# A change to a kernel

A Trainium2 kernel in Tile. Each change is traced through the code before it is run; then its result is given, and at the end why.

## The reference

~~~python
import jax, jax.numpy as jnp
from jax import lax
import numpy as np
D_MODEL = 1024
BATCH = 1
SEQ = 1024
DEPTH = 1
N_HEADS = 8
HEAD_DIM = 64
ATTN_WIDTH = N_HEADS * HEAD_DIM
IDX_HEADS = 8
IDX_DIM = 64
TOPK_MAX = 256
Q_BLOCK = 64
POOL_WIDTH = D_MODEL - ATTN_WIDTH
POOL_WINDOWS = (2, 4, 8, 16)
N_POOL_GROUPS = len(POOL_WINDOWS)
POOL_GROUP_DIM = POOL_WIDTH // N_POOL_GROUPS
D_FF = -(-8 * D_MODEL // (3 * 256)) * 256
ROPE_THETA = 10000.0
LN_EPS = 1e-5
ALPHA = (2.0 * DEPTH) ** 0.25
BETA = (8.0 * DEPTH) ** -0.25
N_MOD = 6
IN_SPLITS = (ATTN_WIDTH, ATTN_WIDTH, ATTN_WIDTH, POOL_WIDTH,
             IDX_HEADS * IDX_DIM, IDX_DIM, IDX_HEADS)
W_IN_COLS = sum(IN_SPLITS)
kernel_name = "hymba_dsa_pool_deepnorm_adaln"
def layer_norm(x, g, b):
    xf = x.astype(jnp.float32)
    mu = jnp.mean(xf, axis=-1, keepdims=True)
    var = jnp.mean(jnp.square(xf - mu), axis=-1, keepdims=True)
    y = (xf - mu) * lax.rsqrt(var + LN_EPS)
    return (y * g.astype(jnp.float32) + b.astype(jnp.float32)).astype(x.dtype)
def rope(x, pos):
    d = x.shape[-1]
    inv_freq = ROPE_THETA ** (-jnp.arange(0, d, 2, dtype=jnp.float32) / d)
    ang = pos[:, None] * inv_freq[None, :]
    cos = jnp.cos(ang)[None, :, None, :]
    sin = jnp.sin(ang)[None, :, None, :]
    xf = x.astype(jnp.float32)
    x1, x2 = jnp.split(xf, 2, axis=-1)
    out = jnp.concatenate([x1 * cos - x2 * sin, x2 * cos + x1 * sin], axis=-1)
    return out.astype(x.dtype)
def dsa_sparse_attention(q, k, v, iq, ik, iw):
    B, S = q.shape[0], q.shape[1]
    k_sel = min(TOPK_MAX, S // 4)
    nblk = S // Q_BLOCK
    pos_k = jnp.arange(S)
    ik_f = ik.astype(jnp.float32)
    def to_blocks(a):
        return a.reshape((B, nblk, Q_BLOCK) + a.shape[2:]).swapaxes(0, 1)
    def one_block(args):
        qb, iqb, iwb, t0 = args
        pos_q = t0 + jnp.arange(Q_BLOCK)
        causal = pos_k[None, :] <= pos_q[:, None]
        logits = jnp.einsum('bqhd,bsd->bqhs', iqb.astype(jnp.float32), ik_f) * (IDX_DIM ** -0.5)
        w = iwb.astype(jnp.float32) * (IDX_HEADS ** -0.5)
        score = jnp.einsum('bqh,bqhs->bqs', w, jax.nn.relu(logits))
        score = jnp.where(causal[None], score, -jnp.inf)
        _, idx = lax.top_k(score, k_sel)
        kg = jax.vmap(lambda kb, ib: kb[ib])(k, idx)
        vg = jax.vmap(lambda vb, ib: vb[ib])(v, idx)
        valid = idx <= pos_q[None, :, None]
        s = jnp.einsum('bqhd,bqkhd->bhqk', qb.astype(jnp.float32),
                       kg.astype(jnp.float32)) * (HEAD_DIM ** -0.5)
        s = jnp.where(valid[:, None], s, -jnp.inf)
        p = jax.nn.softmax(s, axis=-1)
        o = jnp.einsum('bhqk,bqkhd->bqhd', p, vg.astype(jnp.float32))
        return o.astype(q.dtype)
    starts = jnp.arange(nblk, dtype=jnp.int32) * Q_BLOCK
    out = lax.map(one_block, (to_blocks(q), to_blocks(iq), to_blocks(iw), starts))
    return out.swapaxes(0, 1).reshape(B, S, N_HEADS * HEAD_DIM)
def causal_multiscale_pool(u):
    B, S = u.shape[0], u.shape[1]
    ug = u.reshape(B, S, N_POOL_GROUPS, POOL_GROUP_DIM).astype(jnp.float32)
    cs = jnp.concatenate([jnp.zeros((B, 1, N_POOL_GROUPS, POOL_GROUP_DIM), jnp.float32),
                          jnp.cumsum(ug, axis=1)], axis=1)
    t = jnp.arange(S)
    outs = []
    for g, win in enumerate(POOL_WINDOWS):
        start = jnp.maximum(t + 1 - win, 0)
        sums = cs[:, t + 1, g] - cs[:, start, g]
        cnt = (t + 1 - start).astype(jnp.float32)
        outs.append(sums / cnt[None, :, None])
    pooled = jnp.stack(outs, axis=2)
    return (pooled - ug).astype(u.dtype)
def hybrid_mixer(h, w_in, w_pool, pool_scale, w_o):
    B, S = h.shape[0], h.shape[1]
    proj = h @ w_in
    offs = list(np.cumsum(IN_SPLITS)[:-1])
    q, k, v, u, iq, ik, iw = jnp.split(proj, offs, axis=-1)
    pos = jnp.arange(S, dtype=jnp.float32)
    q = rope(q.reshape(B, S, N_HEADS, HEAD_DIM), pos)
    k = rope(k.reshape(B, S, N_HEADS, HEAD_DIM), pos)
    v = v.reshape(B, S, N_HEADS, HEAD_DIM)
    iq = rope(iq.reshape(B, S, IDX_HEADS, IDX_DIM), pos)
    ik = rope(ik[:, :, None, :], pos)[:, :, 0, :]
    attn = dsa_sparse_attention(q, k, v, iq, ik, iw)
    pooled = causal_multiscale_pool(u)
    pool_out = jnp.einsum('bsgc,gcd->bsgd', pooled, w_pool).reshape(B, S, POOL_WIDTH) * pool_scale
    return jnp.concatenate([attn, pool_out], axis=-1) @ w_o
def swiglu(h, w_gate, w_up, w_down):
    return (jax.nn.silu(h @ w_gate) * (h @ w_up)) @ w_down
def setup_inputs(seed: int = 0) -> dict:
    key = jax.random.key(seed)
    ks = jax.random.split(key, 16)
    f32 = jnp.float32
    x = jax.random.normal(ks[0], (BATCH, SEQ, D_MODEL), f32)
    c = jax.random.normal(ks[1], (BATCH, D_MODEL), f32)
    w_mod = jax.random.normal(ks[2], (DEPTH, D_MODEL, N_MOD * D_MODEL), f32) * (0.5 * D_MODEL ** -0.5)
    b_mod = 0.02 * jax.random.normal(ks[3], (DEPTH, N_MOD * D_MODEL), f32)
    col_scale = np.concatenate([
        np.full(ATTN_WIDTH, 1.0), np.full(ATTN_WIDTH, 1.0),
        np.full(ATTN_WIDTH, BETA), np.full(POOL_WIDTH, BETA),
        np.full(IDX_HEADS * IDX_DIM, 1.0), np.full(IDX_DIM, 1.0), np.full(IDX_HEADS, 1.0)
    ]).astype(np.float32) * (D_MODEL ** -0.5)
    w_in = jax.random.normal(ks[4], (DEPTH, D_MODEL, W_IN_COLS), f32) * jnp.asarray(col_scale)
    w_pool = jax.random.normal(ks[5], (DEPTH, N_POOL_GROUPS, POOL_GROUP_DIM, POOL_GROUP_DIM), f32) * (POOL_GROUP_DIM ** -0.5)
    pool_scale = 1.0 + 0.1 * jax.random.normal(ks[6], (DEPTH, POOL_WIDTH), f32)
    w_o = jax.random.normal(ks[7], (DEPTH, D_MODEL, D_MODEL), f32) * (BETA * D_MODEL ** -0.5)
    ln1_g = 1.0 + 0.02 * jax.random.normal(ks[8], (DEPTH, D_MODEL), f32)
    ln1_b = 0.02 * jax.random.normal(ks[9], (DEPTH, D_MODEL), f32)
    w_gate = jax.random.normal(ks[10], (DEPTH, D_MODEL, D_FF), f32) * (D_MODEL ** -0.5)
    w_up = jax.random.normal(ks[11], (DEPTH, D_MODEL, D_FF), f32) * (BETA * D_MODEL ** -0.5)
    w_down = jax.random.normal(ks[12], (DEPTH, D_FF, D_MODEL), f32) * (BETA * D_FF ** -0.5)
    ln2_g = 1.0 + 0.02 * jax.random.normal(ks[13], (DEPTH, D_MODEL), f32)
    ln2_b = 0.02 * jax.random.normal(ks[14], (DEPTH, D_MODEL), f32)
    return {"x": x, "c": c, "w_mod": w_mod, "b_mod": b_mod, "w_in": w_in,
            "w_pool": w_pool, "pool_scale": pool_scale, "w_o": w_o,
            "ln1_g": ln1_g, "ln1_b": ln1_b, "w_gate": w_gate, "w_up": w_up,
            "w_down": w_down, "ln2_g": ln2_g, "ln2_b": ln2_b}
def reference(x, c, w_mod, b_mod, w_in, w_pool, pool_scale, w_o,
              ln1_g, ln1_b, w_gate, w_up, w_down, ln2_g, ln2_b):
    for l in range(DEPTH):
        mod = jax.nn.silu(c) @ w_mod[l] + b_mod[l]
        shift1, scale1, gate1, shift2, scale2, gate2 = [m[:, None, :] for m in jnp.split(mod, N_MOD, axis=-1)]
        h = x * (1.0 + scale1) + shift1
        mix = hybrid_mixer(h, w_in[l], w_pool[l], pool_scale[l], w_o[l])
        x = layer_norm(ALPHA * x + gate1 * mix, ln1_g[l], ln1_b[l])
        h = x * (1.0 + scale2) + shift2
        ffn = swiglu(h, w_gate[l], w_up[l], w_down[l])
        x = layer_norm(ALPHA * x + gate2 * ffn, ln2_g[l], ln2_b[l])
    return x
_drawn_inputs = setup_inputs
def setup_inputs(seed=0):
    import zlib
    import numpy as np
    out = dict(_drawn_inputs(seed))
    spreads = {}
    factors = {'b_mod': 8.0,
     'pool_scale': 8.0,
     'ln1_g': 8.841,
     'ln1_b': 8.357,
     'ln2_g': 7.54,
     'ln2_b': 7.87}
    for name, (base, spread) in spreads.items():
        noise = np.random.default_rng([zlib.crc32(name.encode()), seed]).standard_normal(out[name].shape)
        drawn = base * np.exp(spread * noise) if base else spread * noise
        out[name] = __import__('jax').numpy.asarray(drawn.astype(out[name].dtype))
    for name, factor in factors.items():
        out[name] = (out[name] * factor).astype(out[name].dtype)
    return out
~~~

## The kernel

This version passes the check below. Parts that the changes do not touch are left out, as marked.

~~~python
import math
from contextlib import ExitStack
import numpy as np
import concourse.bass as bass
import concourse.tile as tile
from concourse import mybir
from concourse.masks import make_identity
from concourse._compat import with_exitstack
F32 = mybir.dt.float32
F32R = mybir.dt.float32r
I32 = mybir.dt.int32
I16 = mybir.dt.int16
# ... lines 13 to 16 left out
P = 128
S = 1024
D = 1024
NT = S // P
KT = D // P
# ... lines 22 to 24 left out
FF = 2816
NFP = FF // P // 2
ALPHA = 2.0 ** 0.25
# ... lines 28 to 37 left out
AHEAD_SMALL = 2
NORM = 2
NORM_SMALL = 2
STEP_ORDER = "SPNT"
COPY_N = 4
COPY_V = (0,)
START_A = 5
MODS = (8, 2)
Q_AT = ((1, 0), (2, 0))
WARM = 66
SLACK = {"V": 0.3, "A": 0.4}
SYNC = 0.06
# ... lines 50 to 61 stand in the diff
    GRAIN = 64
    def __init__(self):
        self.sbuf = [np.zeros(4096), np.full(4096, " "), np.zeros(4096), np.full(4096, " ")]
        self.psum, self.prev = {}, {}
        self.dma = 0.0
        self.fill = None
    def place(self, ap):
        if ap.name in self.prev or ap.name in self.psum:
            p = self.psum.setdefault(ap.name, [np.zeros(2), np.full(2, " "), np.zeros(2), np.full(2, " ")])
            o = ap.offset % 1024
            return p, slice(o // 512, (o + ap.shape[-1] - 1) // 512 + 1) if len(ap.shape) == 2 else slice(0, 2)
        rng = getattr(ap.tensor, "manual_sbuf_range", None)
        if rng is None:
            return None
        es = {F32: 4, F32R: 4, I32: 4}.get(ap.dtype, 2)
        dims = list(ap.ap)
        lo = ap.offset % dims[0][0] if dims[0][0] else ap.offset
        hi = lo
        for st, n in dims[1:]:
            if st < 0:
                lo += st * (n - 1)
            else:
                hi += st * (n - 1)
        g = self.GRAIN
        return self.sbuf, slice((rng[0] + es * lo) // g, (rng[0] + es * hi) // g + 1)
    def ready(self, q, outs, ins):
        t = 0.0
        for aps, kinds in ((outs, (0, 2)), (ins, (0,))):
            for ap in aps:
                if (p := self.place(ap)) is not None:
# ... lines 92 to 97 left out
    def done(self, q, outs, ins, t):
        for aps, k in ((ins, 2), (outs, 0)):
            for ap in aps:
                if (p := self.place(ap)) is not None:
                    p[0][k][p[1]] = np.maximum(p[0][k][p[1]], t) if k else t
                    p[0][k + 1][p[1]] = q
class Queue:
    def __init__(self, tc, eng, name, pinned, times):
        self.tc, self.eng, self.name, self.pinned, self.times, self.t = tc, eng, name, pinned, times, 0.0
    def cost(self, op, out, k):
# ... lines 108 to 110 left out
        if self.name == "T":
            return 0.107 if op == "transpose" else max(n, 60) / 2400
        if self.name == "A":
            return max(0.19, 0.05 + n * 0.00088) + (0.09 if "accum_out" in k else 0)
        if self.name == "G":
# ... lines 116 to 119 left out
    def __getattr__(self, op):
        f = getattr(self.eng, op)
        def call(*a, **k):
            tm = self.times
            aps = [x for x in list(a) + list(k.values()) if hasattr(x, "tensor")]
            outs = aps[:1] + ([k["accum_out"]] if "accum_out" in k else []) + ([a[-1]] if op == "tensor_tensor_reduce" else [])
            ins = aps[1:]
            if self.name == "S":
                at = tm.ready("S", outs, ins)
                tm.dma = max(tm.dma, at) + outs[0].nbytes() / 320e3
                tm.done("S", outs, ins, tm.dma + 2.0)
                return f(*a, **k)
            if tm.fill is not None:
                tm.fill(self, tm.ready(self.name, outs, ins))
            ins_ = f(*a, **k)
            if aps:
                at = max(self.t, tm.ready(self.name, outs, ins))
                self.t = at + self.cost(op, aps[0], k)
                tm.done(self.name, outs, ins, self.t)
            if self.name in self.pinned:
# ... lines 140 to 143 left out
def decoder_layer_kernel(
# ... lines 145 to 148 left out
    lncol_in, ln_in, wg_in, wup_in, wd_in, out,
):
    nc = tc.nc
    pinned, times = set(), Times()
    V, A, G, T, SP = (Queue(tc, e, n, pinned, times) for e, n in
                      ((nc.vector, "V"), (nc.scalar, "A"), (nc.gpsimd, "G"), (nc.tensor, "T"), (nc.sync, "S")))
    area, at = {}, (nc.sbuf_base + 31) // 32 * 32
    for nm_, words in (("H", 16384), ("K", 8192), ("V", 8192), ("W", 8192), ("X", 8640), ("C", 1280),
                       ("R", 3072), ("G", 1024), ("T", 2048)):
        area[nm_] = at
# ... lines 159 to 163 left out
    def buf(where, off, n, name, dt=F32):
        return nc.alloc_sbuf_tensor_at(f"{name}_{where}{off}", [P, n], dt, offset=area[where] + 4 * off).ap()
    n_ps = [0]
    ps_ring = {"ps1": [], "ps2": [], "ps3": []}
    def ps_tile(pool, tag, n, depth, nm):
        n_ps[0] += 1
        t = pool.tile([P, n], F32, tag=tag, name=f"{nm}_{n_ps[0]}")
# ... lines 171 to 174 left out
    def psA(nm="pa"):
        return ps_tile(ps1, "ps1", 512, 4, nm)
    def psB(nm="pb"):
        return ps_tile(ps2, "ps2", 1024, 2, nm)
    hT = [buf("H", k * 2048, 2048, "hT", F32R) for k in range(KT)]
    WS = [buf("W", k * 2048, 2048, "ws", F32R) for k in range(4)]
    RAW = [buf("R", i * 1024, 1024, "raw") for i in range(3)]
    GR = buf("G", 0, 1024, "gr")
# ... lines 183 to 213 left out
    def split(dst, raw, n, lo_eng=None):
        A.activation(dst[:, 0:n], raw, AF.Copy)
        (lo_eng or V).tensor_tensor(dst[:, n : 2 * n], raw, f_(dst[:, 0:n]), ALU.subtract)
    def load_w(dst, src, lo_eng=None):
# ... lines 218 to 226 left out
    SPLITS = ((0, 0), (0, 1), (1, 0))
# ... lines 228 to 242 left out
    for _ in range(WARM):
# ... lines 244 to 360 left out
    g2_d = tc.dram_tile([1, 1024], F32, name="g2_d")
# ... lines 362 to 468 left out
        for ps_, e, ks in ((ps_e, 0, kE), (ps_o, 1, kO)):
# ... lines 470 to 515 left out
    def bisect(tiles, cols, on_act):
# ... lines 517 to 525 left out
        w_ = lambda i: (i + 1) / 8
# ... lines 527 to 554 left out
        def search_a(bits, low):
            V.memset(cand, 0.5 - float(1 << (bits - 1)))
            for b in range(bits - 1, -1, -1):
# ... lines 558 to 562 left out
                half = float(1 << (b - 1)) if b > 0 else 1.0
# ... lines 564 to 590 left out
        for m, i in enumerate(tiles):
            n = P * (i + 1)
            sc = score(i)
            T1 = one(M, m)
# ... lines 595 to 624 left out
        st[0] = q.t
# ... lines 626 to 629 left out
    def fill(q, until):
        while True:
            todo = [st for st in streams if (st[1][0] == q.name and start(st) + st[1][1] <= until + SLACK.get(q.name, 0.0))
# ... lines 633 to 677 left out
        G.affine_select(dg, dg, pattern=[[-1, P]], compare_op=ALU.is_ge, fill=NEG, base=0, channel_multiplier=1)
# ... lines 679 to 781 left out
    for n_, (kind, a, b) in enumerate(groups):
# ... lines 783 to 863 left out
    def u_exp(u):
# ... lines 865 to 868 left out
        bias = cmask[:, 128:256] if i == 0 else cmask if i == 1 else score(i)
        o_ = []
        cols = stat_cols(4)
        for e, pp in enumerate(live[u]):
# ... lines 873 to 876 left out
            V.tensor_tensor_reduce(sm, pp[:, 0:n], bias, -0.125, 3.0e38, ALU.add, ALU.min, mx)
            A.activation(sm, sm, AF.Exp, bias=mx, scale=-1.0, accum_out=su)
            o_.append((sm, su))
        live[u] = o_, cols[:, 2:4]
    def u_norm(u):
        o_, sums = live[u]
        V.reciprocal(sums, sums)
        for sm, su in o_:
            G.tensor_scalar(sm, sm, su, 0.0, ALU.mult, ALU.add)
    n_cp = [0]
    def u_trans(u):
        g, pr, i = u
        for e, (sm, st) in enumerate(live.pop(u)[0]):
            for j0 in range(0, i + 1, 4):
                m = min(4, i + 1 - j0)
                pt = psA("pT")
                for j in range(m):
                    T.transpose(pt[:, j * P : (j + 1) * P], sm[:, (j0 + j) * P : (j0 + j + 1) * P], ident)
                pv = pt[:, 0 : m * P].rearrange("p (j q) -> p j q", q=P)
                q0 = (i % 2) * P
                dst = ptb[pr % 2][e][:, j0 : j0 + m, q0 : q0 + P]
                n_cp[0] += 1
                if n_cp[0] % COPY_N in COPY_V:
                    V.tensor_copy(dst, pv)
                else:
                    A.activation(dst, pv, AF.Copy)
    def pair_pv(g, pr):
        po = psA("o")
        J = 2 * g + 1
        for m, j in enumerate([0] + [J] + list(range(1, J))):
            q0 = P if j == J else 0
            for e in (0, 1):
                T.matmul(po[64 * e : 64 * e + 64, q0:256], vst[j // 4][:, j % 4, 2 * pr + e], ptb[pr % 2][e][:, j, q0:256],
                         start=(m == 0), stop=(m == J))
        return po
    def pair_cat(g, pr, po):
        ca = cat_slot(g)
        A.activation(ca[:, pr * 256 : (pr + 1) * 256], po[:, 0:256], AF.Copy)
        V.tensor_tensor(ca[:, 1024 + pr * 256 : 1024 + (pr + 1) * 256], po[:, 0:256], f_(ca[:, pr * 256 : (pr + 1) * 256]), ALU.subtract)
    HR = buf("H", 0, 28672, "hr", F32R)
    WO = [buf("V", 4096 + q * 2048, 2048, "wo", F32R) for q in (0, 1)] + [HR[:, 16384 + q * 2048 : 16384 + (q + 1) * 2048] for q in range(6)]
    wo_raw = {}
    def wo_load(k):
        wo_raw[k] = raw_slot()
        SP.dma_start(wo_raw[k], wo_in[k])
        G.tensor_tensor(wo_raw[k], wo_raw[k], GR, ALU.mult)
    def wo_split(k):
        split(WO[k], wo_raw[k], 1024)
    PLT = HR[:, 10240:16384].rearrange("p (g a q t) -> p g a q t", a=2, q=4, t=256)
    PLT0 = buf("T", 0, 2048, "plT", F32R).rearrange("p (a q t) -> p a q t", a=2, q=4)
    pl_raw = {}
    def pool_load(q):
        pl_raw[q] = raw_slot()
        SP.dma_start(pl_raw[q], pool_d[q])
    def pool_split(q):
        r = pl_raw[q].rearrange("p (g t) -> p g t", t=256)
        for hi, lo, src in ((PLT0[:, 0, q], PLT0[:, 1, q], r[:, 0]),
                            (PLT[:, ::-1, 0, q], PLT[:, ::-1, 1, q], r[:, 1:4])):
            A.activation(hi, src, AF.Copy)
            V.tensor_tensor(lo, src, f_(hi), ALU.subtract)
# ... lines 937 to 942 left out
    for n_, u in enumerate(units):
        g, pr, i = u
        for step in STEP_ORDER:
# ... lines 946 to 956 left out
            elif step == "T":
# ... lines 958 to 960 left out
        if n_ >= MODS[0]:
            for _ in range(MODS[1]):
# ... lines 963 to 975 left out
    for _ in mod_steps:
# ... lines 977 to 980 left out
    for k in range(3, KT):
# ... lines 982 to 984 left out
        wo_split(k)
        if k >= 4:
            pool_split(k - 4)
    XR = [buf("X", t * 1024, 1024, "res") for t in range(NT)]
    ORDER = [7, 6, 5, 4, 3, 2, 1, 0]
    for t in ORDER:
        SP.dma_start(XR[t], x_in[t * P : (t + 1) * P, :])
    def cat_op(k, lo, t):
        g, q0 = t // 2, (t % 2) * P
        if k < 4:
            b = lo * 1024 + k * 256 + q0
# ... lines 996 to 1002 stand in the diff
            V.bn_stats(st[:, q * 6 : (q + 1) * 6], z[:, lo:hi])
        V.bn_aggr(mv, st)
        V.tensor_scalar(v, mv[:, 1:2], LN_EPS, None, ALU.add)
        V.tensor_scalar(y.bitcast(I32), v.bitcast(I32), 1, None, ALU.logical_shift_right)
        V.tensor_scalar(w, v, -0.5, None, ALU.mult)
        V.tensor_scalar(y.bitcast(I32), y.bitcast(I32), -1.0, 1597463007.0, ALU.mult, ALU.add)
        for _ in range(3):
            V.tensor_scalar(a, y, w, y, ALU.mult, ALU.mult)
# ... lines 1011 to 1018 stand in the diff
        if len(cols) == 1:
            G.tensor_scalar(z, z, y, 0.0, ALU.mult, ALU.add)
            G.tensor_tensor(z, z, b, ALU.add)
            return
        for lo, hi in cols:
            V.scalar_tensor_tensor(z[:, lo:hi], z[:, lo:hi], y, b[:, lo:hi], ALU.mult, ALU.add)
    def wo_mm(pp, t, k, c):
        for m, (a, b) in enumerate(SPLITS):
            T.matmul(pp, cat_op(k, a, t), WO[k][:, b * 1024 + c * 512 : b * 1024 + (c + 1) * 512],
                     start=(k == 0 and m == 0), stop=(k == KT - 1 and m == 2))
    def wo_evac(t, c, pp):
        z = XR[t][:, c * 512 : (c + 1) * 512]
        V.scalar_tensor_tensor(z, z, float(np.float32(ALPHA)), pp, ALU.mult, ALU.add)
    B11, T3, T2, B21, T1, T4, B22 = range(7)
    TOK = HR.rearrange("p (i b w) -> p i b w", b=7, w=1024)
    STAGE = [buf("W", g * 2048, 2048, "stage") for g in range(4)]
    def staged(i, b):
        s_, q = (0 if b in (B11, B21, B22, 7) else 1), {B11: 0, B21: 1, B22: 2, 7: 3, T1: 0, T2: 1, T3: 2, T4: 3}[b]
        return STAGE[(1 if i == 3 else 3) - s_][:, q * 512 : (q + 1) * 512]
    def region_t(t):
        z, i = XR[t], (7 - t) // 2
        for c in range(2):
            q = staged(i, (B11, B21, 7, B22)[2 * (t % 2) + c])
            pt = psA("xT")
            for k in range(4):
                T.transpose(pt[:, k * P : (k + 1) * P], z[:, (4 * c + k) * P : (4 * c + k + 1) * P], ident)
            for k in range(4):
                kk = 4 * c + k
                s_, b_ = h2c[:, kk : kk + 1], h2c[:, 8 + kk : 9 + kk]
                dst = q[:, k * P : (k + 1) * P]
                if c == 0 and t < 2:
# ... lines 1050 to 1065 stand in the diff
    RING += [buf("T", q * 1024, 1024, "wblk", F32R) for q in range(2)]
    NRING = len(RING)
    FIRST = [buf("R", 2048, 1024, "wblk", F32R)] + RING + [buf("W", 6144 + q * 1024, 1024, "wblk", F32R) for q in range(2)]
    SETS = [buf("R", 0, 2048, "wraw"), buf("W", 0, 2048, "wraw")]
    ACTS = {"A11": buf("W", 4096, 1024, "act", F32R), "S4": buf("W", 5120, 1024, "act", F32R),
            "A12": buf("W", 2048, 1024, "act", F32R), "A22": buf("W", 3072, 1024, "act", F32R),
            "S1": buf("R", 2048, 1024, "act", F32R),
            "S2": buf("W", 6144, 1024, "act", F32R), "S3": buf("W", 7168, 1024, "act", F32R)}
    PLAIN = [ACTS[a_] for a_ in ("A11", "S1", "A12", "A22")]
    GTMP = [buf("V", 4096 + q * 512, 512, "gtmp") for q in range(4)]
    UTMP = [buf("X", 8192 + q * 512, 512, "utmp") for q in range(3)]
    STEPS = (("A11", B11), ("S3", T3), ("S2", T2), ("A12", B21), ("S1", T1), ("S4", B22), ("A22", T4))
    DOWN = (("A11", "B11", True, (22,)), ("A12", "B21", False, (11,)), ("S1", "T1", True, (22,)), ("A22", "T4", False, (-21,)),
            ("S3", "T3", True, (22,)), ("S4", "B22", False, (-12,)), ("S2", "T2", True, (22,)))
    loads, blocks = [], []
    for p in range(NFP):
        sets = {}
        for kind in ("g", "d", "u"):
            if kind == "d" and not 1 <= p < NFP - 1:
                continue
            n_set = sets[kind] = len(loads)
            loads.append((kind, p - 1 if kind == "d" else p))
        names = {"g": [s_[0] for s_ in STEPS], "d": [d_[1] for d_ in DOWN], "u": [s_[0] for s_ in STEPS]}
        for kind in DOWN_AT if "d" in sets else "g" * 7 + "u" * 7:
            w_ = names[kind].pop(0)
            blocks.append((sets[kind], w_, not names[kind]))
    for p in (NFP - 2, NFP - 1):
        blocks += [(len(loads), (fi, c), fi * c == 1) for c in (0, 1) for fi in (0, 1)]
        loads.append(("d", p))
    pos = {"prep": 0, "made": 0, "low": 0, "used": 0}
    def block(n):
        if n < 7:
            return FIRST[n]
        if n < len(blocks) - 8 or n >= len(blocks) - 4:
            return RING[(n - 7) % NRING]
        return TOK[:, 1, n + 8 - len(blocks)]
    def raw_set(n):
        return SETS[(n + 1) % 2 if n else 0]
    def load_set(n, half=None):
        if n < len(loads):
            kind, p = loads[n]
            dst, src = raw_set(n), {"g": wg_in, "u": wup_in, "d": wd_in}[kind][p]
# ... lines 1108 to 1113 stand in the diff
    FROM = {"A11": 0, "S3": 0, "S2": 0, "A12": 1, "S1": 2, "A22": 3, "S4": 1,
            "B11": 0, "B21": 2, "T1": 0, "T4": 2, "T3": 1, "B22": 3, "T2": 0}
    def steps_of(n):
        w_ = blocks[n][1]
        return PREP.get(w_, ()) if type(w_) is str else (2 * w_[0] + w_[1],)
    def from_of(n):
        w_ = blocks[n][1]
        return FROM[w_] if type(w_) is str else 2 * w_[0] + w_[1]
    def quad(n, q):
        return raw_set(blocks[n][0])[:, q * 512 : (q + 1) * 512]
    def block_prep():
        n = pos["prep"]
        pos["prep"] += 1
        for st in steps_of(n):
            if type(st) is int:
                x = quad(n, st)
                G.tensor_tensor(x, x, GR[:, st % 2 * 512 : (st % 2 + 1) * 512], ALU.mult)
            else:
                G.tensor_tensor(quad(n, st[0]), quad(n, st[1]), quad(n, st[2]), getattr(ALU, st[3]))
    def block_high():
        n = pos["made"]
        pos["made"] += 1
        A.activation(block(n)[:, 0:512], quad(n, from_of(n)), AF.Copy)
    def block_low():
# ... lines 1138 to 1144 stand in the diff
        if n_set and end:
            load_set(n_set + 2, 1 if loads[n_set][0] != "d" else None)
    def make_block():
        if pos["made"] < len(blocks):
            block_prep()
            block_high()
            block_low()
    def may_prep():
        n = pos["prep"]
# ... lines 1154 to 1161 stand in the diff
    class Slot:
        used = 0
        def copy(self):
            pass
        vec = sums = act = copy
    def gu_step(kind, n, i0, ni, act, halves=True, turned=0):
        gu_blk[n] = pos["used"] + (n if i0 + ni < 4 else n == 4 and halves)
        j = slice(i0 * P, (i0 + ni) * P)
        if n in (0, 1, 3):
            gu_bank["ADxB"[n]] = psA("gu")[:, 0 : ni * P]
        banks = dict(gu_bank)
        ps_ = banks["ADABAAD"[n]]
        def mm(out_, m_, ks, new):
            w_, b = block(gu_blk[m_]), STEPS[m_][1]
            pv = out_.rearrange("p (i q) -> p i q", q=P)
            for k in ks:
                for m, (x, y) in enumerate(SPLITS):
                    T.matmul(pv, w_[:, x * 512 + k * P : x * 512 + (k + 1) * P], TOK[:, i0 : i0 + ni, b, y * 512 + k * P : y * 512 + (k + 1) * P],
                             start=(new and k == 0 and m == 0), stop=(k == 3 and m == 2), skip_group_check=True)
        mm(ps_, n, range(2 if n == 3 and halves else 4), n in (0, 1, 3))
        if n == 4 and halves:
            mm(banks["B"], 3, (2, 3), False)
        gt = [GTMP[3 * turned], GTMP[1], GTMP[2], GTMP[3 - 3 * turned]]
        t1, t2, t4 = (x[:, j] for x in ((gt[0], gt[1], gt[3]) if kind == "g" else UTMP))
        outs = {4: ((3, t4), (0, t1)), 5: ((1, ps_),), 6: ((2, t2),)}.get(n, ())
# ... lines 1187 to 1189 left out
        def copy():
            if n in (0, 2, 4):
                A.activation((t1, None, t2, None, t4)[n], ps_, AF.Copy)
        def vec():
            for q, val in outs:
                if n == 4:
                    V.tensor_tensor(val, val, banks["D" if q == 3 else "B"], ALU.add)
                elif n == 6:
                    V.tensor_tensor(val, val, ps_, ALU.add)
                if kind == "u":
                    V.tensor_tensor(place(q)[:, j], place(q)[:, j], val, ALU.mult)
            if kind == "u" and n == 5 and type(act) is dict:
                V.tensor_tensor(UTMP[0], place(1), place(3), ALU.add)
        def high(nm_, src):
            x = act[nm_]
            A.activation(x[:, 0:512], src, AF.Copy)
            pend_low.append(lambda: (G if nm_ in ACT_G else V).tensor_tensor(x[:, 512:1024], src, f_(x[:, 0:512]), ALU.subtract))
        def sums():
            if kind == "u" and type(act) is dict:
# ... lines 1209 to 1215 stand in the diff
                if kind == "g":
                    A.activation(place(q)[:, j], val, AF.Silu)
                elif type(act) is list:
                    high(q, place(q))
                elif q == 1:
                    high("S1", UTMP[0])
                else:
                    high({0: "A11", 2: "A12", 3: "A22"}[q], place(q))
        sl.copy, sl.vec, sl.sums, sl.act = copy, vec, sums, act_
        return sl
    pend_low, pend_high, low_by = [], [], [False]
    def at_once(sl):
        sl.copy()
        sl.vec()
        sl.act()
        pos["used"] += sl.used
        while pos["made"] < may_make():
            make_block()
    last_slot = [Slot()]
    def slot(sl):
        prev, last_slot[0] = last_slot[0], sl
        prev.vec()
        lows, pend_low[:] = list(pend_low), []
        highs, pend_high[:] = list(pend_high), []
        all_low()
        for f in lows:
            f()
        prev.sums()
        while pos["prep"] <= may_make() and may_prep():
            block_prep()
        for _ in range(min(2, may_make() - pos["made"])):
            if pos["prep"] == pos["made"]:
                if not may_prep():
                    all_low()
                block_prep()
            block_high()
        for f in highs:
            f()
        prev.act()
        sl.copy()
        pos["used"] += sl.used
    def all_low():
        while pos["low"] < pos["made"]:
            block_low()
# ... lines 1260 to 1263 left out
    pw = psB("wo")
    first[(7, 0)], first[(7, 1)] = pw[:, 0:512], pw[:, 512:1024]
    pw = psB("wo")
    first[(6, 0)], first[(6, 1)] = pw[:, 0:512], pw[:, 512:1024]
    first[(5, 0)], first[(5, 1)] = psA("wo"), psA("wo")
    for k in range(KT):
        for t in (7, 6, 5):
            for c in range(2):
                wo_mm(first[(t, c)], t, k, c)
    for t in (5, 7, 6):
        for c in range(2):
            wo_evac(t, c, first[(t, c)])
# ... lines 1276 to 1285 stand in the diff
            pw = psB("wo")
            ps_ = pw[:, 0:512], pw[:, 512:1024]
        for c in range(2):
            for k in range(KT):
                wo_mm(ps_[c], t, k, c)
            for at in ((t, c), (t, c + 0.5)):
                if at in mid:
# ... lines 1293 to 1341 stand in the diff
    def down_step(p, n):
        a_, w_, new, (to,) = DOWN[n]
        wd_ = block(pos["used"])
        if new:
            bank.update({i: ps_tile(ps3, "ps3", 512, 4, "dn") for i in range(4)})
        banks = dict(bank)
        for i in range(4):
            for m, (a, b) in enumerate(SPLITS):
                T.matmul(banks[i], ACTS[a_][:, a * 512 + i * P : a * 512 + (i + 1) * P], wd_[:, b * 512 : (b + 1) * 512],
                         start=(new and m == 0), stop=(m == 2), skip_group_check=True)
        sl = Slot()
        sl.used = 1
# ... lines 1354 to 1385 stand in the diff
    lnb2 = raw_set(len(loads) - 2)
    SP.dma_start(lnb2, ln_in[1:2, :].to_broadcast([P, 2048]))
    for t in ORDER:
        parts = (0, 512, 1024) if t != ORDER[-1] else (0, 512, 768, 1024)
        for c0, c1 in zip(parts, parts[1:]):
            c, n = c0 // 512, c1 - c0
            pp = psA("dn")[:, 0:n]
            for q in range(4):
                wd_ = block(pos["used"] + 4 * (q // 2) + 2 * c + q % 2)
                for m, (a, b) in enumerate(SPLITS):
                    T.matmul(pp, act_op(acts[2 * q : 2 * q + 2], a, t), wd_[:, b * 512 + c0 % 512 : b * 512 + c0 % 512 + n],
                             start=(q == 0 and m == 0), stop=(q == 3 and m == 2))
            z = XR[t][:, c0:c1]
            V.tensor_tensor(z, z, pp, ALU.add)
        z, g_, b_ = XR[t], lnb2[:, 0:1024], lnb2[:, 1024:2048]
        cols = [(0, 1024)]
        if t in ORDER[0:-LAST_V]:
            layer_norm_tile(z)
            G.tensor_tensor(z, z, g_, ALU.mult)
            G.tensor_tensor(z, z, b_, ALU.add)
        else:
            if t == ORDER[-1]:
                cols = [(0, 512), (512, 1024)]
            layer_norm_tile(z, parts, (g_, b_, cols))
        for lo, hi in cols:
            SP.dma_start(out[t * P : (t + 1) * P, lo:hi], z[:, lo:hi])
def host_layout(inputs):
    a = {k: np.asarray(v) for k, v in inputs.items()}
    f = np.ascontiguousarray
    x = a["x"][0]
    wmod = a["w_mod"][0].reshape(8, P, 6, 8, P)
    wmt = a["w_mod"][0].T.reshape(6, 8, P, D)
    bmod = a["b_mod"][0].reshape(6, 8, P)
    win = a["w_in"][0]
    pos = np.arange(S, dtype=np.float32)
    ex = (-np.arange(0, HD, 2, dtype=np.float32) / np.float32(HD)).astype(np.float64)
    inv = (10000.0 ** ex).astype(np.float32)
    ang = (pos[:, None] * inv[None, :]).astype(np.float64)
    cos, sin = np.cos(ang).astype(np.float32), np.sin(ang).astype(np.float32)
    cs = np.concatenate([cos, cos, -sin, sin], axis=1)
    cnt = np.ones((4, 16), np.float32)
    for g, w in enumerate(WINDOWS):
        for t in range(16):
            cnt[g, t] = np.float32(w) / np.float32(min(t + 1, w))
    gu = lambda w: f(w.reshape(8, P, NFP, 2, P).transpose(2, 1, 3, 0, 4).reshape(NFP, P, 2048))
    pair = lambda w: f(w.reshape(4, 2, P, 512).transpose(0, 2, 1, 3).reshape(4, P, 1024))
    return {
        "x": f(x),
        "xT": f(x.T.reshape(8, P, S)),
        "c": f(a["c"][0].reshape(8, P).T),
        "cs": f(cs.reshape(8, P, 128).transpose(1, 0, 2).reshape(P, 1024)),
        "cnt": f(np.broadcast_to(cnt.reshape(1, 64), (P, 64))),
        "crow": f(a["c"][0].reshape(1, D)),
        "wma": f(np.stack([wmt[1], wmt[0]], axis=2).reshape(8, P, 2048)),
        "wmc": f(wmt[3:5]),
        "wmg": f(np.stack([wmod[:, :, 2], wmod[:, :, 5]]).reshape(2, 8, P, 1024)),
        "bcol": f(np.concatenate([np.stack([bmod[1].T, bmod[0].T], axis=2).reshape(P, 16), bmod[3].T, bmod[4].T], axis=1)),
        "bg": f(np.stack([bmod[2].reshape(-1), bmod[5].reshape(-1)])),
# ... lines 1444 to 1450 left out
        "pscale": f(a["pool_scale"][0].reshape(4, P).T),
        "wo": f(a["w_o"][0].reshape(8, P, 1024)),
        "lncol": f(np.concatenate([a["ln1_g"][0].reshape(8, P).T, a["ln1_b"][0].reshape(8, P).T], axis=1)),
        "ln": f(np.stack([np.concatenate([a["ln1_g"][0], a["ln1_b"][0]]), np.concatenate([a["ln2_g"][0], a["ln2_b"][0]])])),
        "wg": gu(a["w_gate"][0]),
        "wup": gu(a["w_up"][0]),
        "wd": f(a["w_down"][0].reshape(NFP, 2, P, 1024).transpose(0, 2, 1, 3).reshape(NFP, P, 2048)),
    }
_INS = ["x", "xT", "c", "cs", "cnt", "crow", "wma", "wmc", "wmg", "bcol", "bg", "wiq", "wikw", "wu", "wq", "wk", "wv",
        "wpool", "pscale", "wo", "lncol", "ln", "wg", "wup", "wd"]
def kernel(**inputs):
# ... lines 1462 to 1468 left out
    for name in _INS:
        a = host[name]
        arrays[f"in_{name}_dram"] = a
        args.append(nc.dram_tensor(f"in_{name}_dram", a.shape, _mybir.dt.from_np(a.dtype), kind="ExternalInput").ap())
    args.append(nc.dram_tensor("out_0_dram", (S, D), _mybir.dt.float32, kind="ExternalOutput").ap())
# ... lines 1474 to 1477 left out
~~~

## The check

Each version is built for the chip and then run in the instruction-level simulator with its race detector on. The run must end, and the outputs must be finite and agree with the reference within bounds. A version can fail by a data race, a semaphore race, a deadlock, NaN or inf, wrong values, a read of memory that it has not written, or a refusal by the build. The simulator fills memory that was never written with NaN and refuses most reads of bytes that still belong to an earlier tile. Tile gives a tile its slot at its first write; tiles of one tag take their slots in the order in which the code first writes them, while other ready work may be reordered; a deadlock over slots is found when the kernel is built. The race detector takes semaphore waits and drains, with what follows from them, as order. Queue order serves between TensorE's matmuls and transposes, except in the row-tile case below; on another engine it does not order a compute instruction's write after an earlier compute instruction's read, whatever the distance. It also counts as data races, when nothing orders them, two engines on one PSUM bank and 32-partition quadrant, reads included; two matmuls from different row tiles of one tiling mode into one bank and quadrant; and two Pool instructions in which different Q7 cores both read or both write the same 16 partitions, the cores being counted from each operand's start partition. A wait on an engine's compute instruction covers its earlier compute instructions. Most reads of SBUF or PSUM bytes last written under another tensor's name are refused, padding included.

## Change 1, to the kernel above

~~~diff
--- before.py
+++ after.py
@@ -50,12 +50,16 @@
 UPDATE = "G"
 POOL_AT = 3
 REGION_G = ((1, 2, 4, 5, 6), (1, 2, 4, 5, 6), (1, 2, 4, 6), (1, 2, 4, 6))
-ACT_G = ("S4",)
-LOW_G = ("u5", "u6", "g0", "g1")
-DOWN_AT = "ggdgdggdggdduduuduuuu"
-AFF_G = (7, 5, 3, 1)
+ACT_G = ("A12", "S3")
+FIRST_G = ()
+RETURN_AT = {"g0": "", "g1": "G", "g2": "G", "g3": "G", "g4": "G", "g5": "G", "g6": "G", "u0": "G", "u1": "G", "u2": "GV", "u3": "GV", "u4": "GV", "u5": "G", "u6": "G"}
+SHIFT_AT = (0, 0, 0, 1, 1, 1, 1, 1, 1, 1, 1, 2, 2, 0)
+SUM_G = ()
+LOW_G_END = ("u3", "u4")
+LOW_G = ("d2", "d3", "d4", "d6", "g0", "g1", "g6", "u0", "u1", "u4", "u5", "u6")
+DOWN_AT = "gdggdggdgguddduduuuuu"
 LAST_V = 2
-MID = ((3, 0), (3, 0.5), (3, 1), (2, 0), (2, 0.5), (2, 1), (1, 0), (0, 0))
+MID = ((3, 0), (3, 0.5), (3, 1), (2, 0), (2, 0.5), (2, 1), (1, 0))
 def f_(ap):
     return ap.bitcast(F32)
 class Times:
@@ -996,7 +1000,7 @@
             return cat_slot(g)[:, b : b + P]
         return (PLT[:, 3 - g] if g else PLT0)[:, lo, k - 4, q0 : q0 + P]
     stat[0] = buf("C", 1152, 128, "stat")
-    def layer_norm_tile(z, parts=(0, 512, 1024), affine=None):
+    def layer_norm_tile(z, parts=(0, 512, 1024), affine=None, later=False):
         c = stat_cols(32)
         v, y, a, nm, w, mv, st = c[:, 0:1], c[:, 1:2], c[:, 2:3], c[:, 3:4], c[:, 4:5], c[:, 6:8], c[:, 8 : 2 + 6 * len(parts)]
         for q, (lo, hi) in enumerate(zip(parts, parts[1:])):
@@ -1011,8 +1015,8 @@
             V.tensor_scalar(y, a, 1.5, y, ALU.add, ALU.mult)
         if affine is None:
             V.tensor_scalar(nm, mv[:, 0:1], -1.0, y, ALU.mult, ALU.mult)
-            A.activation(z, z, AF.Identity, bias=nm, scale=y)
-            return
+            end = lambda: A.activation(z, z, AF.Identity, bias=nm, scale=y)
+            return end if later else end()
         g, b, cols = affine
         for lo, hi in cols:
             V.scalar_tensor_tensor(z[:, lo:hi], z[:, lo:hi], mv[:, 0:1], g[:, lo:hi], ALU.subtract, ALU.mult)
@@ -1050,16 +1054,14 @@
                     V.tensor_scalar(dst, pt[:, k * P : (k + 1) * P], s_, b_, ALU.mult, ALU.add)
                 else:
                     A.activation(dst, pt[:, k * P : (k + 1) * P], AF.Identity, bias=b_, scale=s_)
-    def region_sums(i):
+    def region_sums(i, which=(T1, T3, T2, T4)):
         f = lambda b: staged(i, b)
-        q12 = f(7)
-        V.tensor_tensor(f(T1), q12, f(B11), ALU.subtract)
-        G.tensor_tensor(f(T3), f(B22), q12, ALU.subtract)
-        V.tensor_tensor(f(T2), f(B22), f(T1), ALU.subtract)
-        V.tensor_tensor(f(T4), f(B21), f(T2), ALU.subtract)
-    def region_split(i):
+        for b in which:
+            x, y = {T1: (7, B11), T3: (B22, 7), T2: (B22, T1), T4: (B21, T2)}[b]
+            (G if b == T3 else V).tensor_tensor(f(b), f(x), f(y), ALU.subtract)
+    def region_split(i, which=(B11, T3, T2, B21, T1, B22, T4)):
         f = lambda b: staged(i, b)
-        for b in (B11, T3, T2, B21, T1, T4, B22):
+        for b in which:
             A.activation(TOK[:, i, b, 0:512], f(b), AF.Copy)
             (G if b in REGION_G[i] else V).tensor_tensor(TOK[:, i, b, 512:1024], f(b), f_(TOK[:, i, b, 0:512]), ALU.subtract)
     RING = [buf("V", 6144, 1024, "wblk", F32R), buf("V", 7168, 1024, "wblk", F32R)]
@@ -1108,6 +1110,8 @@
             if half is not None:
                 dst, src = (x.rearrange("p (r c w) -> p r c w", r=2, c=2)[:, :, half, :] for x in (dst, src))
             SP.dma_start(dst, src)
+        there.update((n, h) for h in (0, 1) if half in (None, h))
+    there = set()
     PREP = {"S3": ((0, 0, 2, "subtract"),), "S2": ((0, 3, 0, "subtract"),), "S1": ((2, 2, 3, "add"),), "S4": ((1, 1, 0, "subtract"),),
             "B11": (0,), "B21": (2,), "T1": (1, (0, 1, 0, "subtract")), "T4": (3, (0, 3, 0, "subtract"), (2, 0, 2, "subtract")),
             "T3": ((1, 3, 1, "subtract"),)}
@@ -1138,7 +1142,7 @@
         n = pos["low"]
         pos["low"] += 1
         n_set, w_, end = blocks[n]
-        by = G if low_by[0] or loads[n_set][0] == "d" and type(w_) is str else V
+        by = G if low_by[0] else V
         by.tensor_tensor(block(n)[:, 512:1024], quad(n, from_of(n)), f_(block(n)[:, 0:512]), ALU.subtract)
         if n_set and w_ == "S4":
             load_set(n_set + 2, 0)
@@ -1154,8 +1158,9 @@
         if n == len(blocks):
             return False
         outs = {st if type(st) is int else st[0] for st in steps_of(n)}
+        reads = outs.union(*(st[1:3] for st in steps_of(n) if type(st) is not int), {from_of(n)})
         return not any(blocks[m][0] == blocks[n][0] and from_of(m) in outs for m in range(pos["low"], n)) \
-            and all(blocks[m][0] != blocks[n][0] - 2 for m in range(pos["low"], n))
+            and all((blocks[n][0], q % 2) in there for q in reads)
     def may_make():
         return min(len(blocks), pos["used"] + NRING + (4 if pos["used"] >= len(blocks) - 11 else 0))
     gu_bank, gu_blk = {}, {}
@@ -1209,7 +1214,7 @@
                 g11, g12, g21, g22 = gt
                 todo_ = {5: (("S3", UTMP[2], g11, g21),), 6: (("S2", UTMP[0], UTMP[0], g11), ("S4", UTMP[1], UTMP[0], g12))}.get(n, ())
                 for nm_, dst, x, y in todo_:
-                    (G if nm_ == "S3" else V).tensor_tensor(dst, x, y, ALU.subtract)
+                    (G if nm_ in SUM_G else V).tensor_tensor(dst, x, y, ALU.subtract)
                     pend_high.append(lambda nm_=nm_, dst=dst: high(nm_, dst))
         def act_():
             for q, val in outs:
@@ -1276,10 +1281,19 @@
     for t in (7, 6, 5):
         layer_norm_tile(XR[t])
     SP.dma_start(GR, ln_in[0:1, 0:1024].to_broadcast([P, 1024]))
-    mid = [lambda: region_t(7), lambda: region_t(6), lambda: (region_sums(0), region_split(0)), lambda: region_t(5), lambda: region_t(4),
-           lambda: (region_sums(1), region_split(1)), lambda: region_t(3), lambda: (region_t(2), region_sums(2))]
+    def E(rc, i):
+        t = 7 - 2 * i if rc >= 20 else 6 - 2 * i
+        return XR[t][:, 0:512] if rc % 10 == 1 else XR[t][:, 512:1024]
+    z22_d = tc.dram_tile([4, P, 512], F32, name="z22_d")
+    def scale_(t):
+        V.scalar_tensor_tensor(XR[t], XR[t], float(np.float32(ALPHA)), GR, ALU.mult, ALU.mult)
+        if t % 2:
+            SP.dma_start(z22_d[(7 - t) // 2], E(22, (7 - t) // 2))
+    mid = [lambda: (region_t(7), scale_(7)), lambda: (region_t(6), scale_(6)), lambda: (region_sums(0), region_split(0)),
+           lambda: (region_t(5), scale_(5)), lambda: (region_t(4), scale_(4)),
+           lambda: (region_sums(1), region_split(1)), lambda: (region_t(3), scale_(3))]
     mid = dict(zip(MID, mid))
-    for t in (4, 3, 2, 1, 0):
+    for t in (4, 3, 2, 1):
         if t == 4:
             ps_ = psA("wo"), psA("wo")
         else:
@@ -1293,49 +1307,93 @@
                     mid[at]()
         for c in range(2):
             wo_evac(t, c, ps_[c])
-        layer_norm_tile(XR[t])
+        if t > 1:
+            layer_norm_tile(XR[t])
         if t == 2:
             load_set(0)
-        if t == 1:
-            make_block()
-    for _ in range(4):
-        make_block()
-    region_split(2)
+    block_prep()
+    block_high()
+    block_low()
+    pinned.update("TVAG")
+    norm1 = layer_norm_tile(XR[1], later=True)
+    region_t(2)
+    block_prep()
+    pw = psB("wo")
+    ps_ = pw[:, 0:512], pw[:, 512:1024]
+    def wo_last(*ks):
+        for k in ks:
+            for m, (a, b) in enumerate(SPLITS):
+                for c in range(2):
+                    T.matmul(ps_[c], cat_op(k, a, 0), WO[k][:, b * 1024 + c * 512 : b * 1024 + (c + 1) * 512],
+                             start=(k == 1 and m == 0), stop=(k == 3 and m == 2))
+    wo_last(1, 4, 5)
+    block_high()
+    region_sums(2)
+    scale_(2)
+    norm1()
+    block_low()
+    block_prep()
+    region_split(2, (B11, T3))
+    wo_last(6, 7)
+    region_t(1)
+    block_high()
+    block_low()
+    region_split(2, (T2, B21))
+    wo_last(0, 2, 3)
+    region_sums(3, (T3,))
+    region_split(2, (T1, B22, T4))
+    block_prep()
+    block_high()
+    block_low()
+    block_prep()
+    block_high()
+    block_low()
+    scale_(1)
     lnb = buf("W", 5120, 1024, "lnb")
     SP.dma_start(lnb, ln_in[0:1, 1024:2048].to_broadcast([P, 1024]))
-    for _ in range(2):
-        make_block()
-    load_set(1)
+    for c in range(2):
+        wo_evac(0, c, ps_[c])
+    norm0 = layer_norm_tile(XR[0], later=True)
+    todo = [E(r, i) for i in range(4) for r in (11, 12, 21)]
+    def shift(n, eng):
+        for z in todo[0:n]:
+            eng.tensor_tensor(z, z, lnb[:, 0:512] if z.offset % 1024 == 0 else lnb[:, 512:1024], ALU.add)
+        del todo[0:n]
     for n in range(7):
         at_once(gu_step("g", n, 0, 2, None))
+        if n == 0:
+            block_prep()
+            block_high()
+            block_low()
+            block_prep()
+            block_high()
+            block_low()
+            load_set(1)
+            norm0()
         if n == 1:
-            region_t(1)
+            region_split(3, (T3, B22))
+        if n == 2:
+            region_t(0)
+            A.activation(lnb, lnb, AF.Copy, scale=float(np.float32(ALPHA)))
+        if n == 4:
+            region_sums(3, (T1, T2))
+            region_split(3, (B11,))
+            scale_(0)
+            SP.dma_start(GR, g2_d.to_broadcast([P, 1024]))
         if n == 5:
-            region_t(0)
-            region_sums(3)
-            region_split(3)
+            region_split(3, (T2, B21))
+    region_sums(3, (T4,))
+    region_split(3, (T1, T4))
     load_set(2)
-    def E(rc, i):
-        t = 7 - 2 * i if rc >= 20 else 6 - 2 * i
-        return XR[t][:, 0:512] if rc % 10 == 1 else XR[t][:, 512:1024]
-    todo = list(ORDER)
-    def affine(n=0):
-        if todo:
-            t = todo.pop(0)
-            V.tensor_tensor(XR[t], XR[t], GR, ALU.mult)
-            (G if t in AFF_G else V).tensor_tensor(XR[t], XR[t], lnb, ALU.add)
-            if t % 2 == 0:
-                for to in (12, 21):
-                    G.tensor_tensor(E(to, (7 - t) // 2), E(to, (7 - t) // 2), E(22, (7 - t) // 2), ALU.subtract)
-            if not todo:
-                SP.dma_start(GR, g2_d.to_broadcast([P, 1024]))
     for n in range(7):
-        at_once(gu_step("g", n, 2, 2, None))
-        if n in (1, 3, 5, 6):
-            affine()
+        low_by[0] = n in FIRST_G
+        slot(gu_step("g", n, 2, 2, None))
+        shift(SHIFT_AT[n], G)
     for n in range(7):
+        low_by[0] = n + 7 in FIRST_G
         slot(gu_step("u", n, 0, 4, ACTS))
-        affine()
+        shift(SHIFT_AT[n + 7], G)
+    assert not todo
     pairs.close()
     ps3 = ctx.enter_context(tc.tile_pool(name="ps3", bufs=4, space=bass.MemoryType.PSUM))
     bank = {}
@@ -1354,32 +1412,40 @@
         def adds():
             for i in range(4):
                 z = E(abs(to), i)
-                op = ALU.add if to > 0 else ALU.subtract
-                if p == 0 and (n == 0 or not new):
-                    V.scalar_tensor_tensor(z, z, float(np.float32(ALPHA)), banks[i], ALU.mult, op)
+                if p == 0 and n == 0:
+                    A.activation(z, banks[i], AF.Copy)
                 else:
-                    V.tensor_tensor(z, z, banks[i], op)
+                    V.tensor_tensor(z, z, banks[i], ALU.add if to > 0 else ALU.subtract)
         sl.copy = adds
         return sl
     acts = PLAIN + [TOK[:, 0, q] for q in range(4)]
-    turn = [(to, i) for i in range(4) for to in (12, 21)]
+    zb, lb = buf("W", 6144, 2048, "zback"), buf("W", 5120, 512, "lback")
+    turn = []
+    for i in range(4):
+        z = zb[:, i * 512 : (i + 1) * 512]
+        turn += [(z, z, lb), (E(12, i), E(12, i), E(22, i)), (E(21, i), E(21, i), E(22, i)), (E(22, i), E(22, i), z)]
     pinned.update("TVAG")
     for p in range(1, NFP):
         n_of = {"g": 0, "d": 0, "u": 0}
         for kind in DOWN_AT if p < NFP - 1 else "g" * 7 + "u" * 7:
             n = n_of[kind]
             n_of[kind] += 1
-            low_by[0] = kind + str(n) in LOW_G
+            low_by[0] = kind + str(n) in (LOW_G if p < NFP - 1 else LOW_G_END)
             if kind == "d":
                 slot(down_step(p - 1, n))
             else:
                 to = None if kind == "g" else ACTS if p < NFP - 2 else PLAIN if p < NFP - 1 else acts[4:8]
                 slot(gu_step(kind, n, 0, 4, to, kind == "u" or p == NFP - 1, p % 2))
-                for to, i in turn[0:0 if p < NFP - 1 else 1 + (kind == "g" and n % 3 == 1)]:
-                    G.tensor_tensor(E(to, i), E(to, i), E(22, i), ALU.add)
-                    turn.remove((to, i))
+            if p == NFP - 2 and kind + str(n) == "d6":
+                SP.dma_start(zb.rearrange("p (i w) -> p i w", w=512), z22_d.rearrange("i p w -> p i w"))
+                SP.dma_start(lb, ln_in[0:1, 1536:2048].to_broadcast([P, 512]))
+            if p == NFP - 1 and kind + str(n) == "g0":
+                A.activation(lb, lb, AF.Copy, scale=float(np.float32(ALPHA)))
+            for e in RETURN_AT[kind + str(n)] if p == NFP - 1 else ():
+                (G if e == "G" else V).tensor_tensor(*turn.pop(0), ALU.add)
     assert not turn
     pinned.clear()
+    low_by[0] = False
     while last_slot[0].used or pend_low or pos["low"] < len(blocks):
         slot(Slot())
     assert pos["made"] == len(blocks) == pos["used"] + 8
~~~

### Trace

**Step 1. The hunks, in order.**
- Constants: new `FIRST_G`, `RETURN_AT`, `SHIFT_AT`, `SUM_G`, `LOW_G_END`; altered `ACT_G`, `LOW_G`, `DOWN_AT`; `MID` drops to 7.
- `layer_norm_tile` gains `later`, which returns the closing activation as a closure.
- `region_sums` and `region_split` take a list of blocks (STAGE in area W, TOK in HR).
- `load_set` records `(n, half)` in `there`; `block_low` and `may_prep` change engine and condition.
- S2, S3 and S4 sums move to V.
- `scale_` and `z22_d` (a DRAM tile) are new; the `mid` list is shorter.
- The t=0 output projection leaves the loop and becomes `wo_last`, interleaved with block making and with the region 2 split. `lnb`, `shift` and the gu loops are rewritten.
- `down_step` copies at p=0, n=0. `zb` and `lb` are new buffers in W; the `turn` list is rebuilt.

**Step 2. Counts in the constants.** `SHIFT_AT` sums to 0+0+0+8·1+2+2+0 = 12. `todo` has 4·3 = 12, so `assert not todo` holds. `turn` has 4·4 = 16 entries. `RETURN_AT` pops 6 over g1 to g6, 2 over u0 and u1, 6 over u2 to u4, and 2 over u5 and u6, which makes 16. `DOWN_AT` holds g 7, d 7, u 7. No assertion trips here.

**Step 3. Which blocks are made when?** `block(n)` for n < 7 gives `FIRST`: R2048, V6144, V7168, T0, T1024, W6144, W7168.
- Block 0 goes into R2048 before `wo_last`.
- Block 1 (V6144) is written by the `block_high()` after `wo_last(1, 4, 5)`. `WO[1]` is `buf("V", 4096 + 2048, 2048)`, V6144..8192, and its last reader is k=1, already issued; the start flag `k == 1 and m == 0` agrees.
- Block 2 (V7168) comes later still.
- Blocks 3 and 4 (area T, over `PLT0`) follow all of `wo_last`.
- Blocks 5 and 6 (W6144 and W7168, over STAGE[3]) are made after gu step n=0, by which time region 2 is split.

Seven blocks in all, and each overwrite sits behind its readers in the code.

**Step 4. Does the split of region 2 also sit behind its readers?** The split writes `TOK[:, 2, b]`. `TOK = HR.rearrange("p (i b w) -> p i b w", b=7, w=1024)` puts that at word (14 + b)·1024 of HR. `B11, T3, T2, B21, T1, T4, B22 = range(7)` gives:
- B11 at 14336..15360, T3 at 15360..16384;
- T2 at 16384..17408, B21 at 17408..18432;
- T1 at 18432..19456, T4 at 19456..20480, B22 at 20480..21504.

In the same tensor, `[HR[:, 16384 + q * 2048 : 16384 + (q + 1) * 2048] for q in range(6)]` places `WO[2]` at 16384..18432, `WO[3]` at 18432..20480 and `WO[4]` at 20480..22528. `PLT` is `HR[:, 10240:16384]`.

- First call, `region_split(2, (B11, T3))`: 14336..16384 is `PLT[:, 2]`, group g=1, read for t=2 and t=3 only. Both are finished.
- Second call, `region_split(2, (T2, B21))`: it writes 16384..18432, exactly all of `WO[2]`. At that point `wo_last(1, 4, 5)` and `wo_last(6, 7)` have run. The next line is `wo_last(0, 2, 3)`, whose k=2 trip reads `WO[2][:, b * 1024 + c * 512 : ...]`.
- Third call, `(T1, B22, T4)`: `WO[3]` and `WO[4]` have been read by then.

So the second call overwrites weights that t=0 still needs.

**Step 5. Could something put the right weights back, or order the matmul first?** The only printed writer of `WO[k]` is `wo_split`, long before. Nothing printed between the two lines reloads it. Tile takes dependencies in program order: the matmul's read follows the two writes, so it waits for them and sees the new bytes. That is an ordered read after write, hence no race. The bytes carry the name of the one tensor `hr` and F32R, so no refusal for another tensor's data arises.

**Step 6. What does the k=2 trip compute?** For b=0, c=0, `WO[2][:, 0:512]` is now the rounded high part of T2. For b=0, c=1, words 512..1024 hold T2's low part. For b=1, the columns are B21's high and low parts. The contribution of attention columns 256..383 through `w_o` is thus replaced, for tokens 0..127, by products with modulated activations. `w_o` values are of order 0.02; the activations come from a layer norm with a gain near 8.8 and are far larger. `wo_evac(0, c, ps_[c])` adds that into `XR[0]`. The layer norm keeps it finite, but all 128 rows have a different direction, and they go on to `region_t(0)`, the FFN and the output.

**Step 7. The remaining t=0 and region 3 path.** `region_sums(3, (T3,))` reads B22 and 7, both written by `region_t(1)`. `region_t(0)` at n=2 supplies B11 and B21 before T1, T2 and T4. TOK[3] is at 21504..28672, over `WO[4]` to `WO[7]`, and is first written at gu n=1, after every `wo_last`. `lnb` at W5120 lies over region 2's T3 and T4 staging and is loaded after the last of those splits.

**Step 8. Residual bookkeeping.** E(22) is saved to `z22_d` after `scale_`. Bank sums are copied over E(22) at p=0, n=0, and `turn` adds E(22) to E(12) and E(21) before z is added into E(22). `lb` is columns 512..1023 of the bias times ALPHA, matching E(22). The algebra agrees. `zb` and `lb` lie over S2, S3 and S4, last read by d4 to d6 of p = NFP-2; from there `to` is `PLAIN`, which leaves those alone. Both are written by DMA before their first reads.

**Step 9. `may_prep`.** It now requires `(set, half)` in `there` for each quad read. `load_set(n_set + 2, 0)` after S4 and half 1 at the end fill both halves, and "d" sets load whole. No stall is visible.

**Step 10. Forecast.** The step 4 overwrite is certain on every schedule, since the dependency itself delivers the wrong weights. No race, hang or refusal was found that would come before it. The run should end with finite outputs that are wrong, at least in the first 128 token rows.

Verdict before the run: it gives wrong values (chance of passing: 4 in 100).

### Result

The version gave wrong values.

~~~text
output 0 (1, 1024, 1024): relative error 4.930e-01 (under 2e-2 is asked for); farthest at (0, 14, 148): -46.984737396240234 for 23.30925941467285
~~~

## Trying a fix

Step 4 found this fault: `region_split(2, (T2, B21))` fills `WO[2]` before `wo_last(0, 2, 3)` reads it. The farthest element, (0, 14, 148), is in token row 14, inside t=0; -46.98 for 23.31 and relative error 4.930e-01 fit the foreign products of step 6.

~~~diff
--- before.py
+++ after.py
@@ -1339,6 +1339,6 @@
     block_high()
     block_low()
+    wo_last(0, 2, 3)
     region_split(2, (T2, B21))
-    wo_last(0, 2, 3)
     region_sums(3, (T3,))
     region_split(2, (T1, B22, T4))
~~~

All of `WO[2]` is now read before T2 and B21 replace it, and the split waits for those matmuls. The k order and the start and stop flags stay, and no slot or buffer is added. The failing run reached a comparison without a race or deadlock, so the remaining risk is a numerical slip hidden by the large error, or a changed overlap around the pinned queues. A pass is likely. Chance of passing: 92 in 100.

The patched version passed the check.

The pass confirms that the order of `region_split(2, (T2, B21))` and `wo_last(0, 2, 3)` was the fault; the patched version was not run on a chip. The patch cures it. It gives up only the overlap of the T2 and B21 split with the k=0 matmuls, since those of k=2 must come first in any case and those of k=3 read other words; it keeps the rest of the change. Issuing k=2 in an earlier `wo_last` call, after k=1 with its start flag, would serve too. The other hunks passed together, so none is proven alone.

## Why change 1 failed

The deciding rule comes from the code: its address arithmetic and statement order. Accesses to the same words of one allocation, one of them a write, are ordered as written, so the split had to stand after the last read of the words it fills. The unchanged kernel ran `region_split(2)` after the whole t loop, which kept every read of `WO[2]` in front. A chip would compute the same wrong sums.

The trace in hindsight. The forecast was right. Step 4 decided it, with step 5 showing why it is wrong data and not a race. The failing run supports the prediction of damage in the first 128 token rows, as far as one reported point and the error's size can, and the patched version's pass supports the cause.

Step 1 is false in "S2, S3 and S4 sums move to V": S2 and S4 were already on V through `(G if nm_ == "S3" else V)`, so one sum moves, S3.

Step 9 is false in `"d" sets load whole`: `1 if loads[n_set][0] != "d" else None` tests the set just finished. Set 3, a "d" set, follows set 1, a "u" set, and comes in two halves; set 5, a "g" set, follows set 3 and loads whole. Its conclusion of no stall is unaffected.

Step 8 is false in "from there `to` is `PLAIN`": that holds for p = NFP-2, while for p = NFP-1 `to` is `acts[4:8]` in the u steps and `None` in the g steps. `acts[4:8]` lies in `TOK`, so S2, S3 and S4 are left alone there too, and its conclusion stands.

To carry over. When a change interleaves the last reads of a buffer with writes through another view of the same allocation, put both views in words of that allocation and check, call by call, that each word's last read is written before its first overwrite.
